# A change to a kernel

A Trainium2 kernel in Tile. Each change is traced through the code before it is run; then its result is given, and at the end why.

## The inputs

From the reference program:

~~~python
D_MODEL = 1024
BATCH = 1
SEQ = 512
DEPTH = 2
N_HEADS = 16
HEAD_DIM = D_MODEL // N_HEADS
D_FF = ((8 * D_MODEL // 3 + 127) // 128) * 128
CONV_WIDTH = 3
Q_BLOCK = 128
N_MIXERS = 2
N_MOD = 6
RMS_EPS = 1e-6
N_SB_LAYERS = (DEPTH + 1) // 2
N_FOX_LAYERS = DEPTH // 2
kernel_name = "hybrid_stickbreak_fox_convffn"
_drawn_inputs = setup_inputs
def setup_inputs(seed: int = 0) -> dict:
    key = jax.random.key(seed)
    ks = jax.random.split(key, 20)
    f32 = jnp.float32
    d, f, h = D_MODEL, D_FF, N_HEADS
    def nrm(k, shape, s):
        return jax.random.normal(k, shape, f32) * s
    return {
        "x": nrm(ks[0], (BATCH, SEQ, d), 1.0),
        "c": nrm(ks[1], (BATCH, d), 1.0),
        "w_mod": nrm(ks[2], (DEPTH, d, N_MOD * d), 0.5 * d ** -0.5),
        "b_mod": nrm(ks[3], (DEPTH, N_MOD * d), 0.02),
        "g_mix_pre": 1.0 + nrm(ks[4], (DEPTH, d), 0.05),
        "g_mix_post": 1.0 + nrm(ks[5], (DEPTH, d), 0.05),
        "w_qkv": nrm(ks[6], (DEPTH, d, 3 * d), d ** -0.5),
        "w_o": nrm(ks[7], (DEPTH, d, d), d ** -0.5),
        "w_fg": nrm(ks[8], (N_FOX_LAYERS, d, h), d ** -0.5),
        "b_fg": 3.0 + nrm(ks[9], (N_FOX_LAYERS, h), 0.5),
        "g_ffn_pre": 1.0 + nrm(ks[10], (DEPTH, d), 0.05),
        "g_ffn_post": 1.0 + nrm(ks[11], (DEPTH, d), 0.05),
        "w_ffn_gate": nrm(ks[12], (DEPTH, d, f), d ** -0.5),
        "w_ffn_up": nrm(ks[13], (DEPTH, d, f), d ** -0.5),
        "w_conv": nrm(ks[14], (DEPTH, CONV_WIDTH, f), CONV_WIDTH ** -0.5),
        "b_conv": nrm(ks[15], (DEPTH, f), 0.02),
        "w_ffn_down": nrm(ks[16], (DEPTH, f, d), f ** -0.5),
    }
def setup_inputs(seed=0):
    import zlib
    import numpy as np
    out = dict(_drawn_inputs(seed))
    spreads = {}
    factors = {'g_ffn_post': 2.927, 'b_conv': 7.668}
    for name, (base, spread) in spreads.items():
        noise = np.random.default_rng([zlib.crc32(name.encode()), seed]).standard_normal(out[name].shape)
        drawn = base * np.exp(spread * noise) if base else spread * noise
        out[name] = __import__('jax').numpy.asarray(drawn.astype(out[name].dtype))
    for name, factor in factors.items():
        out[name] = (out[name] * factor).astype(out[name].dtype)
    return out
~~~

## The kernel

This version passes the check below.

~~~python
from contextlib import ExitStack
import concourse.bass as bass
import concourse.tile as tile
from concourse import mybir
from concourse.masks import make_identity
from concourse._compat import with_exitstack
F32 = mybir.dt.float32
F32R = mybir.dt.float32r
BF16 = mybir.dt.bfloat16
AF = mybir.ActivationFunctionType
ALU = mybir.AluOpType
AX = mybir.AxisListType
P = 128
D = 1024
S = 512
NT = S // P
ND = D // P
NH = 16
HD = 64
NPAIR = NH // 2
F = 2816
NF = F // P
DEPTH = 2
EPS = 1e-6
BIG = 1e30
MULN = 256
NS = 44
RES = 4
UNITS = [[10, 10, 10, 11, 10, 9, 10, 11, 9, 10, 10, 12, 8, 10, 4, 9, 6],
         [18, 12, 12, 12, 12, 12, 13, 12, 12, 12, 11, 9, 10, 10, 4, 9, 5]]
SH_A, SC_A, GT_A, SH_F, SC_F, GT_F = range(6)
@with_exitstack
def trunk(ctx, tc, x, c, w_mod, b_mod, g_mix_pre, g_mix_post, w_qkv, w_o, w_fg, b_fg,
          g_ffn_pre, g_ffn_post, w_gate, w_up, w_conv, b_conv, w_down, out):
    nc = tc.nc
    cst = ctx.enter_context(tc.tile_pool(name="cst", bufs=1))
    sb = ctx.enter_context(tc.tile_pool(name="sb", bufs=1))
    pp = ctx.enter_context(tc.tile_pool(name="pp", bufs=8, space=bass.MemoryType.PSUM))
    dr = ctx.enter_context(tc.tile_pool(name="dr", bufs=1, space=bass.MemoryType.DRAM))
    serial = [0]
    def nm(s):
        serial[0] += 1
        return f"{s}_{serial[0]}"
    def bank(s="b"):
        return pp.tile([P, 512], F32, tag="bank", name=nm(s), bufs=8)
    def slot(s, dt=F32R):
        return sb.tile([P, 512], dt, tag="slot", name=nm(s), bufs=NS)
    def t2(s):
        return sb.tile([P, 512], F32, tag="t2", name=nm(s), bufs=4)
    def t4(s, dt=F32):
        return sb.tile([P, D], dt, tag="t4", name=nm(s), bufs=3)
    def tiny(s, n=1):
        return sb.tile([P, n], F32, tag=f"tiny{n}", name=nm(s), bufs=24)
    def junk(n=512):
        return sb.tile([P, n], BF16, tag=f"junk{n}", name=nm("junk"), bufs=1)
    zid = cst.tile([P, S], F32, name="zid")
    nc.vector.memset(zid, 0.0)
    idn = zid[:, S - P :]
    make_identity(nc, idn)
    onesf = cst.tile([P, P], F32, name="onesf")
    nc.vector.memset(onesf, 1.0)
    ones = cst.tile([P, P], F32R, name="ones")
    nc.vector.tensor_copy(ones, onesf)
    mhalf = cst.tile([P, 1], F32, name="mhalf")
    nc.vector.memset(mhalf, -0.5)
    mask = cst.tile([P, P], F32, name="mask")
    nc.gpsimd.memset(mask, 0.0)
    nc.gpsimd.affine_select(mask, mask, pattern=[[-1, P]], compare_op=ALU.is_ge, fill=BIG, base=0, channel_multiplier=1)
    colA = cst.tile([P, P], F32, name="colA")
    colB = [cst.tile([P, 88], F32, name=f"colB{l}") for l in range(DEPTH)]
    xs = cst.tile([P, NT, D], F32, name="xs")
    csil = cst.tile([P, ND], F32, name="csil")
    rowsA, rowsB, rowsC = t2("rowsA"), t2("rowsB"), t2("rowsC")
    nc.sync.dma_start(rowsC[:ND, :P], c.rearrange("b (r p) -> (b r) p", p=P))
    nc.scalar.dma_start(rowsA[:96, :P], b_mod.rearrange("l (r p) -> (l r) p", p=P))
    nc.scalar.dma_start(rowsA[96:112, :P], g_mix_pre.rearrange("l (r p) -> (l r) p", p=P))
    nc.scalar.dma_start(rowsA[112:, :P], g_ffn_pre.rearrange("l (r p) -> (l r) p", p=P))
    def b_col(l, comp):
        return colA[:, 48 * l + 8 * comp : 48 * l + 8 * comp + 8]
    def g_col(l, comp):
        o = (96 if comp == SC_A else 112) + 8 * l
        return colA[:, o : o + 8]
    def mod_columns():
        ps = bank("pcol")
        nc.tensor.transpose(ps[:, :ND], rowsC[:ND, :P], idn[:ND, :ND])
        nc.scalar.activation(csil, ps[:, :ND], AF.Sigmoid)
        nc.vector.tensor_tensor(csil, csil, ps[:, :ND], op=ALU.mult)
        nc.tensor.transpose(ps[:, 128:256], rowsA[:, :P], idn)
        nc.scalar.copy(colA, ps[:, 128:256])
    def conv_rows():
        for l in range(DEPTH):
            nc.sync.dma_start(rowsB[0:66, P * l : P * l + P], w_conv[l].rearrange("k (r p) -> (k r) p", p=P))
            nc.sync.dma_start(rowsB[66:88, P * l : P * l + P], b_conv[l].rearrange("(r p) -> r p", p=P))
    def conv_columns():
        ps = bank("pcol")
        for l in range(DEPTH):
            nc.tensor.transpose(ps[:, P * l : P * l + 88], rowsB[:88, P * l : P * l + P], idn[:88, :88])
        for l in range(DEPTH):
            nc.vector.tensor_copy(colB[l], ps[:, P * l : P * l + 88])
        yield
    made = {}
    def diagonal(dst, src):
        nc.vector.tensor_tensor_reduce(junk(P), src, idn, 1.0, 0.0, op0=ALU.mult, op1=ALU.add, accum_out=dst)
    def mod_part(l, comp):
        row = comp in (GT_A, GT_F)
        acc = sb.tile([P, D], F32, tag="acc", name=nm("acc"), bufs=1)
        lo_c = comp * D
        if row:
            nc.gpsimd.memset(acc, 0.0)
            nc.sync.dma_start(acc[0:1, :], b_mod[l : l + 1, lo_c : lo_c + D])
        for d in range(ND):
            w = t4("wm")
            nc.sync.dma_start(w, w_mod[l, d * P : (d + 1) * P, lo_c : lo_c + D])
            if d == 0 and not row:
                nc.vector.tensor_scalar(acc, w, csil[:, 0:1], None, op0=ALU.mult)
            else:
                nc.vector.scalar_tensor_tensor(acc, w, csil[:, d : d + 1], acc, op0=ALU.mult, op1=ALU.add)
            yield
        ah = t4("ah", F32R)
        nc.scalar.copy(ah, acc)
        al = t4("al", F32R)
        nc.vector.tensor_tensor(al, acc, ah.bitcast(F32), op=ALU.subtract)
        if row:
            res = sb.tile([P, D], F32, tag="gt", name=nm("gt"), bufs=2)
            gp = t4("gp")
            g = (g_mix_post if comp == GT_A else g_ffn_post)[l]
            nc.sync.dma_start(gp, g.rearrange("(o n) -> o n", o=1).to_broadcast([P, D]))
        else:
            res = cst.tile([P, ND], F32, name=nm("mc"))
        yield
        for h in range(2):
            cs = slice(512 * h, 512 * h + 512)
            ps = bank("pm")
            nc.tensor.matmul(ps, ones, ah[:, cs], start=True, stop=False)
            nc.tensor.matmul(ps, ones, al[:, cs], start=False, stop=True)
            if row:
                nc.vector.tensor_tensor(res[:, cs], ps, gp[:, cs], op=ALU.mult)
            else:
                for j in range(4):
                    diagonal(res[:, 4 * h + j : 4 * h + j + 1], ps[:, j * P : (j + 1) * P])
            yield
        if not row:
            nc.vector.tensor_tensor(res, res, b_col(l, comp), op=ALU.add)
            if comp in (SC_A, SC_F):
                nc.vector.scalar_tensor_tensor(res, res, 1.0, g_col(l, comp), op0=ALU.add, op1=ALU.mult)
        made[l, comp] = res
    class Background:
        def __init__(self, parts):
            self.gens = [mod_part(*p) for p in parts]
        def step(self, n=1):
            while n and self.gens:
                try:
                    next(self.gens[0])
                    n -= 1
                except StopIteration:
                    self.gens.pop(0)
        def finish(self):
            while self.gens:
                self.step()
    def split(hi, lo, src, engine=None):
        nc.scalar.copy(hi, src)
        (engine or nc.vector).tensor_tensor(lo, src, hi.bitcast(F32), op=ALU.subtract)
    def raw(src, inner):
        w = sb.tile([P, 1024], F32, tag="wf", name=nm("wf"), bufs=3)
        v = w.rearrange("p (a b) -> p a b", b=inner)
        nc.sync.dma_start(v, src)
        return w
    def w_tile(src, inner, engine=None):
        w = raw(src, inner)
        hi = sb.tile([P, 1024], F32R, tag="wh", name=nm("wh"), bufs=3)
        lo = sb.tile([P, 1024], F32R, tag="wl", name=nm("wl"), bufs=3)
        split(hi, lo, w, engine)
        return hi, lo
    def w_slots(src, inner, engine=None):
        w = raw(src, inner)
        res = []
        for h in range(2):
            hi, lo = slot("sh"), slot("sl")
            split(hi, lo, w[:, 512 * h : 512 * h + 512], engine)
            res.append((hi, lo))
        return res
    class Stream:
        def __init__(self):
            self.keys, self.fns, self.got, self.at = [], [], {}, 0
        def add(self, key, fn):
            self.keys.append(key)
            self.fns.append(fn)
        def upto(self, i):
            while self.at <= min(i, len(self.keys) - 1):
                self.got[self.keys[self.at]] = self.fns[self.at]()
                self.at += 1
        def need(self, key, ahead=2):
            i = self.keys.index(key)
            self.upto(i + ahead)
            return self.got[key]
    ws = Stream()
    for l in range(DEPTH):
        wq = w_qkv[l].rearrange("(d p) e -> p d e", p=P)
        for p in range(NPAIR):
            vs = [((l, "v", p // 2, i), wq[:, 4 * i : 4 * i + 4, 2 * D + p * P : 2 * D + p * P + 256], 256) for i in range(2) if p % 2 == 0]
            qks = [((l, "qk", p, j), wq[:, :, j * D + p * P : j * D + p * P + P], P) for j in range(2)]
            order = vs + qks if p == 0 else qks + vs
            if l == 0:
                order = ([], qks[1:], qks)[p] if p < 3 else order
            for key, src, inner in order:
                ws.add(key, lambda src=src, inner=inner: w_tile(src, inner, nc.gpsimd))
        for p in range(NPAIR):
            fn = w_tile if p < 3 else w_slots
            ws.add((l, "o", p), lambda fn=fn, l=l, p=p: fn(w_o[l, p * P : (p + 1) * P, :].unsqueeze(1), D, nc.gpsimd))
        for f in range(NF):
            for j, w in enumerate((w_gate, w_up)):
                fn = w_slots if (f, j) == (1, 1) else w_tile
                ws.add((l, "gu", f, j), lambda fn=fn, w=w, l=l, f=f: fn(
                    w[l].rearrange("(d p) e -> p d e", p=P)[:, :, f * P : (f + 1) * P], P))
        for f in range(NF):
            fn = w_tile if f < NF - RES else w_slots
            ws.add((l, "dn", f), lambda fn=fn, l=l, f=f: fn(w_down[l, f * P : (f + 1) * P, :].unsqueeze(1), D))
    def halves(w):
        if isinstance(w, tuple):
            return [(w[0][:, 512 * h : 512 * h + 512], w[1][:, 512 * h : 512 * h + 512]) for h in range(2)]
        return w
    def mm3(ps, lhs, rhs, first, last):
        (ah, al), (bh, bl) = lhs, rhs
        nc.tensor.matmul(ps, ah, bh, start=first, stop=False)
        nc.tensor.matmul(ps, ah, bl, start=False, stop=False)
        nc.tensor.matmul(ps, al, bh, start=False, stop=last)
    def rstd(parts):
        v = tiny("v")
        if len(parts) == 2:
            nc.vector.scalar_tensor_tensor(v, parts[0], EPS, parts[1], op0=ALU.add, op1=ALU.add)
        else:
            nc.vector.tensor_scalar(v, parts[0], EPS, None, op0=ALU.add)
        r = tiny("r")
        nc.gpsimd.tensor_tensor(r, v, mhalf, op=ALU.pow)
        return r
    def square(src, engine=None):
        m = tiny("m")
        if engine is nc.vector:
            nc.vector.tensor_tensor_reduce(junk(), src, src, 1.0 / 1024.0, 0.0, op0=ALU.mult, op1=ALU.add, accum_out=m)
        else:
            nc.scalar.activation(junk(), src, AF.Square, scale=1.0 / 32.0, accum_out=m)
        return m
    def new_ht():
        hi = sb.tile([P, ND, S], F32R, tag="hth", name=nm("hth"), bufs=1)
        lo = sb.tile([P, ND, S], F32R, tag="htl", name=nm("htl"), bufs=1)
        return hi, lo
    def block(ht, d, c0, c1):
        return ht[0][:, d, c0:c1], ht[1][:, d, c0:c1]
    def stats(t, engine=None):
        return rstd([square(xs[:, t, 512 * h : 512 * h + 512], engine if h else None) for h in range(2)])
    def scaled(t, r=None, out=None):
        if r is None:
            r = stats(t)
        if out is None:
            out = sb.tile([P, D], F32, tag="xn", name=nm("xn"), bufs=2)
            out = [out[:, 512 * h : 512 * h + 512] for h in range(2)]
        for h in range(2):
            nc.vector.tensor_scalar(out[h], xs[:, t, 512 * h : 512 * h + 512], r, None, op0=ALU.mult)
        return out
    def modulated(t, xn, ht, gcol, shcol):
        ts_ = slice(t * P, (t + 1) * P)
        for h in range(2):
            ps = bank("pt")
            for j in range(4):
                d = 4 * h + j
                nc.tensor.transpose(ps[:, j * P : (j + 1) * P], xn[h][:, j * P : (j + 1) * P], idn)
            hf = t2("hf")
            for j in range(4):
                d = 4 * h + j
                js = slice(j * P, (j + 1) * P)
                nc.scalar.activation(hf[:, js], ps[:, js], AF.Identity, scale=gcol[:, d : d + 1], bias=shcol[:, d : d + 1])
            hi, lo = (x_[:, 4 * h : 4 * h + 4, ts_] for x_ in ht)
            hf = hf.rearrange("p (b k) -> p b k", b=4)
            (nc.scalar.copy if h else nc.vector.tensor_copy)(hi, hf)
            nc.vector.tensor_tensor(lo, hf, hi.bitcast(F32), op=ALU.subtract)
    def postnorm(t, banks, gt):
        ms, us = [square(b) for b in banks], []
        for h in range(2):
            us.append(t2("u"))
            nc.vector.tensor_tensor(us[h], banks[h], gt[:, 512 * h : 512 * h + 512], op=ALU.mult)
        r = rstd(ms)
        for h in range(2):
            x_ = xs[:, t, 512 * h : 512 * h + 512]
            nc.vector.scalar_tensor_tensor(x_, us[h], r, x_, op0=ALU.mult, op1=ALU.add)
    def proj(l, p, j, ht, scale, res, parts=((0, S),)):
        wh, wl = ws.need((l, "qk", p, j))
        ps = bank("pqk")
        for c0, c1 in parts:
            for d in range(ND):
                ds_ = slice(d * P, (d + 1) * P)
                mm3(ps[:, c0:c1], (wh[:, ds_], wl[:, ds_]), block(ht, d, c0, c1), d == 0, d == ND - 1)
                if c1 - c0 == S or d % 2:
                    yield
        res[p, j] = queries(ps, scale) if j == 0 else keys(ps)
    A, B = slice(0, HD), slice(HD, P)
    def queries(ps, scale):
        res = slot("qa"), slot("qb")
        for x_, own, other in ((res[0], A, B), (res[1], B, A)):
            nc.scalar.activation(x_[own], ps[own], AF.Copy, scale=scale)
            nc.vector.scalar_tensor_tensor(x_[other], ps[own], scale, x_[own].bitcast(F32), op0=ALU.mult, op1=ALU.subtract)
        return res
    def keys(ps):
        res = []
        for own, other in ((A, B), (B, A)):
            hi, lo = slot("kh"), slot("kl")
            nc.gpsimd.memset(lo.bitcast(F32)[other], 0.0)
            nc.scalar.copy(hi[own], ps[own])
            nc.gpsimd.tensor_scalar(hi[other], hi[own].bitcast(F32), 1.0, 1.0, op0=ALU.mult, op1=ALU.mult)
            nc.vector.tensor_tensor(lo[own], ps[own], hi[own].bitcast(F32), op=ALU.subtract)
            res.append((hi, lo))
        return res
    def scores(l, hd, qb, q, k):
        n = (qb + 1) * P
        qs = slice(qb * P, n)
        ps = bank("ps")
        for i in range(2):
            nc.tensor.matmul(ps[:, :n], q[hd][:, qs], k[hd][i][:, :n], start=i == 0, stop=i == 1)
        return ps, n
    def stick(ps, n):
        bt, om = slot("bt", F32), slot("om", F32)
        nc.gpsimd.memset(bt[:, n - 1 : n], 0.0)
        nc.scalar.activation(bt[:, : n - 1], ps[:, : n - 1], AF.Sigmoid)
        nc.scalar.activation(ps[:, :n], ps[:, :n], AF.Sigmoid, scale=-1.0)
        nc.vector.tensor_tensor_scan(om[:, :n][:, ::-1], ps[:, :n][:, ::-1], zid[:, S - n :][:, ::-1], 0.0, op0=ALU.mult, op1=ALU.add)
        (nc.gpsimd if n > MULN else nc.vector).tensor_tensor(bt[:, : n - 1], bt[:, : n - 1], om[:, 1:n], op=ALU.mult)
        return bt
    def fox(ps, qb, cum):
        n = (qb + 1) * P
        t = slot("fx", F32)
        m, s, r = tiny("mx"), tiny("sm"), tiny("rc")
        nc.vector.tensor_tensor_reduce(
            t[:, :n].rearrange("p (b k) -> p b k", k=P), ps[:, :n].rearrange("p (b k) -> p b k", k=P), cum(qb),
            1.0, BIG, op0=ALU.add, op1=ALU.min, accum_out=m)
        nc.scalar.activation(t[:, :n], t[:, :n], AF.Exp, scale=-1.0, bias=m, accum_out=s)
        nc.vector.reciprocal(r, s)
        nc.vector.tensor_scalar(t[:, :n], t[:, :n], r, None, op0=ALU.mult)
        return t
    def transposed(probs):
        res = {}
        for kb in range(NT):
            n = (NT - kb) * P
            ps = bank("pa")
            for qb in range(NT - 1, kb - 1, -1):
                nc.tensor.transpose(ps[:, (qb - kb) * P : (qb - kb + 1) * P], probs[qb][:, kb * P : (kb + 1) * P], idn)
            if kb == 1:
                shared = slot("ah"), slot("al")
            hi, lo = (slot("ah"), slot("al")) if kb in (0, 2) else shared
            o = 384 if kb == 3 else 0
            hi, lo = hi[:, o : o + n], lo[:, o : o + n]
            split(hi, lo, ps[:, :n])
            res[kb] = (hi, lo)
            yield res
    def weighted(h, vt, at, o):
        po = bank("po")
        for kb in range(NT):
            lhs = by_head(vt[h // 4, kb])[:, h % 4, :]
            nc.tensor.matmul(po[:, kb * P :], lhs, at[kb][0], start=kb == 0, stop=False)
            nc.tensor.matmul(po[:, kb * P :], lhs, at[kb][1], start=False, stop=kb == NT - 1)
            yield
        hi, lo, f = o
        own, other = ((A, B), (B, A))[h % 2]
        nc.scalar.copy(f[own], po[other])
        nc.vector.tensor_tensor(f[own], po[own], f[own], op=ALU.add)
        if h % 2:
            split(hi, lo, f)
    def by_head(v):
        return v.rearrange("p (h e) -> p h e", h=4)
    def values(l, g, t, ht, vt):
        w = [ws.need((l, "v", g, i), 2 - i) for i in range(2)]
        ps = bank("pv")
        for d in range(ND):
            c = slice(256 * (d % 4), 256 * (d % 4) + 256)
            mm3(ps[:, :256], block(ht, d, t * P, (t + 1) * P), (w[d // 4][0][:, c], w[d // 4][1][:, c]), d == 0, d == ND - 1)
            if d % 2:
                yield
        keep_values(ps[:, :256], g, t, vt)
    def keep_values(ps, g, t, vt):
        vt[g, t] = slot("v")
        dst = by_head(vt[g, t])
        split(dst[:, :, :HD], dst[:, :, HD:], ps.rearrange("p (h e) -> p h e", h=4))
    def forget(ht):
        w = sb.tile([P, ND * NH], F32, tag="fgw", name="fgw", bufs=1)
        nc.sync.dma_start(w.rearrange("p (d h) -> p d h", h=NH), w_fg[0].rearrange("(d p) h -> p d h", p=P))
        bcol = cst.tile([NH, 1], F32, name="bfg")
        nc.sync.dma_start(bcol, b_fg[0].rearrange("(h o) -> h o", o=1))
        wp = sb.tile([P, ND, 3 * NH], F32R, tag="fgp", name="fgp", bufs=1)
        nc.vector.tensor_copy(wp[:, :, NH : 2 * NH], zid[:, : ND * NH].rearrange("p (d h) -> p d h", h=NH))
        split(wp[:, :, :NH], wp[:, :, 2 * NH :], w.rearrange("p (d h) -> p d h", h=NH))
        ps = bank("pf")
        for d in range(ND):
            for i, h_ in enumerate(block(ht, d, 0, S)):
                nc.tensor.matmul(ps[: 3 * NH, :], wp[:, d, :], h_, start=d + i == 0, stop=d + i == ND)
        f, a, e = t2("f"), t2("a"), t2("e")
        f, a, e = f[:NH, :], a[:NH, :], e[:NH, :]
        nc.scalar.copy(a, ps[2 * NH : 3 * NH, :])
        nc.vector.scalar_tensor_tensor(f, ps[:NH, :], bcol, a, op0=ALU.add, op1=ALU.add)
        nc.vector.scalar_tensor_tensor(a, f, -1.0, f, op0=ALU.mult, op1=ALU.max)
        nc.scalar.activation(e, a, AF.Exp, scale=-1.0)
        nc.scalar.activation(a, e, AF.Ln, bias=1.0)
        nc.vector.scalar_tensor_tensor(f, f, 0.0, a, op0=ALU.min, op1=ALU.subtract)
        nc.vector.tensor_tensor_scan(e, f, f, 0.0, op0=ALU.add, op1=ALU.bypass)
        cd = dr.tile([NH, 2 * S], F32, name="cumd")
        cb, eb = (x_.rearrange("p (b k) -> p b k", k=P) for x_ in (cd, e))
        nc.sync.dma_start(cb[:, 3:6], eb[:, 1:4])
        nc.sync.dma_start(cb[:, 0:3], eb[:, 2::-1])
        nc.sync.dma_start(cb[:, 6:8], eb[:, 1::-1])
        def get(h):
            b = t4("cum").rearrange("p (b k) -> p b k", k=P)
            nc.sync.dma_start(b, cd[h : h + 1, :].rearrange("o (b k) -> o b k", k=P).to_broadcast([P, 8, P]))
            for m in (b[:, 0:6:5], b[:, 6:8]):
                nc.gpsimd.tensor_tensor(m, m, mask.unsqueeze(1).to_broadcast([P, 2, P]), op=ALU.add)
            return lambda qb: (b[:, 7:8], b[:, 2:7:4], b[:, 2::-1], b[:, 2:6])[qb]
        return get
    class Filler:
        def __init__(self, gens):
            self.gens = list(gens)
        def run(self, n):
            while n > 0 and self.gens:
                try:
                    next(self.gens[0])
                    n -= 1
                except StopIteration:
                    self.gens.pop(0)
        def finish(self):
            self.run(1 << 30)
    def drain(g):
        for _ in g:
            pass
    def attention(l, qk, vt, ot, filler, units, bg):
        get = cums_of.get(l)
        late, cums = None, {}
        for h in range(NH + 1):
            p, hd = divmod(h, 2)
            done = [0, 0]
            def fill(n=1):
                done[0] += n
                u = (units[h] * min(done[0], 12) + 11) // 12 - done[1]
                done[1] += u
                filler.run(u)
            if h < NH and hd == 0:
                ot.append((slot("oh"), slot("ol"), slot("of", F32)))
            if get and h < NH:
                for i in range(h, min(h + 2, NH)):
                    if i not in cums:
                        cums[i] = get(i)
            probs, at = {}, None
            turned = transposed(late[0]) if late else None
            for qb in range(NT - 1, -1, -1):
                if h < NH:
                    ps, n = scores(l, hd, qb, qk[p, 0], qk[p, 1])
                    probs[qb] = stick(ps, n) if l % 2 == 0 else fox(ps, qb, cums[h])
                    fill()
                if turned:
                    at = next(turned)
                    fill()
            fill(2)
            if late:
                drain(turned)
                for i, _ in enumerate(weighted(late[1], vt, at, ot[late[1] // 2])):
                    if i % 2:
                        fill()
            fill(12)
            late = (probs, h)
            with tc.high_priority(offset=-100):
                bg.step(3 if h > 1 else 0)
    def begin(vt, qk):
        ht = new_ht()
        w0 = w_mod[0].rearrange("(d p) (c j e) -> p d c j e", p=P, c=6, j=ND)
        def load(j):
            res = []
            for i in range(2):
                w = t4("wm") if i else sb.tile([P, D], F32, tag="xn", name=nm("wm"), bufs=2)
                v = w.rearrange("p (d c e) -> p d c e", d=4, c=2)
                for k in range(2):
                    nc.sync.dma_start(v[:, :, k, :], w0[:, 4 * i : 4 * i + 4, (SH_A, SC_A)[k], j, :])
                res.append(v)
            return res
        def weights(j):
            w = sb.tile([P, 1024], F32, tag="wf", name=nm("wf"), bufs=3)
            rows = w_qkv[0, j * P : (j + 1) * P, :]
            nc.sync.dma_start(w[:, 0:512], rows[:, 2 * D : 2 * D + 512])
            if j:
                scores_weights(j, w)
            return w
        def scores_weights(j, w):
            rows = w_qkv[0, j * P : (j + 1) * P, :]
            nc.sync.dma_start(w[:, 512:768], rows[:, 0:256])
            nc.sync.dma_start(w[:, 768:896], rows[:, D : D + P])
        def parted(w, cs=(slice(0, 896),)):
            hi = sb.tile([P, 1024], F32R, tag="wh", name=nm("wh"), bufs=3)
            lo = sb.tile([P, 1024], F32R, tag="wl", name=nm("wl"), bufs=3)
            for c in cs:
                split(hi[:, c], lo[:, c], w[:, c], nc.gpsimd)
                yield hi, lo
        g1 = cst.tile([P, ND], F32, name="g1")
        cols = cst.tile([P, 4 * ND], F32, name="cols0")
        part, xt, acc, H = {}, {}, [], S // 2
        def gather(j, ds_):
            if 0 in ds_:
                a = slot("acc0", F32)
                part[j] = [slot("acch"), a[:, : 2 * P], a[:, 2 * P :]]
            for d in ds_:
                src = w[j][d // 4][:, d % 4].rearrange("p c e -> p (c e)")
                dst = part[j][1 + d % 2]
                if d < 2:
                    nc.vector.tensor_scalar(dst, src, csil[:, d : d + 1], None, op0=ALU.mult)
                else:
                    nc.vector.scalar_tensor_tensor(dst, src, csil[:, d : d + 1], dst, op0=ALU.mult, op1=ALU.add)
        def narrow(j):
            a, f, odd = part[j]
            nc.vector.tensor_tensor(f, f, odd, op=ALU.add)
            yield
            nc.scalar.copy(a[:, : 2 * P], f)
            yield
            nc.vector.tensor_tensor(a[:, 2 * P :], f, a[:, : 2 * P].bitcast(F32), op=ALU.subtract)
        def sums(j, d0=ND // 2):
            gather(j, range(d0, ND))
            parts = narrow(j)
            if j + 1 < ND:
                w[j + 1] = load(j + 1) if j + 1 not in w else w[j + 1]
                gather(j + 1, range(0, 1))
            for _ in range(2):
                next(parts)
            if j + 1 < ND:
                gather(j + 1, range(1, 3))
            drain(parts)
            if j + 1 < ND:
                gather(j + 1, range(3, 4))
        def total(j):
            a = part[j][0]
            part[j].append(bank("pm"))
            ps = part[j][3][:, : 2 * P]
            nc.tensor.matmul(ps, ones, a[:, : 2 * P], start=True, stop=False)
            nc.tensor.matmul(ps, ones, a[:, 2 * P :], start=False, stop=True)
        def columns(j):
            ps = part[j][3]
            m = cols[:, 4 * j : 4 * j + 4]
            for k in range(2):
                diagonal(m[:, k : k + 1], ps[:, k * P : (k + 1) * P])
            nc.vector.tensor_scalar(m[:, 2:3], m[:, 0:1], b_col(0, SH_A)[:, j : j + 1], None, op0=ALU.add)
            nc.vector.tensor_scalar(m[:, 3:4], m[:, 1:2], g1[:, j : j + 1], g_col(0, SC_A)[:, j : j + 1], op0=ALU.add, op1=ALU.mult)
        def modulate(j, h):
            hf = t2("hf")[:, :H]
            m = cols[:, 4 * j : 4 * j + 4]
            nc.scalar.activation(hf, xt[j // 2, h][:, (j % 2) * H : (j % 2 + 1) * H], AF.Identity, scale=m[:, 3:4], bias=m[:, 2:3])
            hi, lo = block(ht, j, h * H, (h + 1) * H)
            nc.scalar.copy(hi, hf)
            return lo, hf, hi
        def rest(m, engine=None):
            lo, hf, hi = m
            (engine or nc.gpsimd).tensor_tensor(lo, hf, hi.bitcast(F32), op=ALU.subtract)
        def multiply(j, i):
            hi, lo = wq[j]
            if i < NT:
                mm3(acc[i], block(ht, j, i * P, (i + 1) * P), (hi[:, :512], lo[:, :512]), j == 0, j == ND - 1)
            else:
                c = slice(512 + P * (i - NT), 512 + P * (i - NT + 1))
                mm3(acc[i], (hi[:, c], lo[:, c]), block(ht, j, 0, S), j == 0, j == ND - 1)
        def turn(t):
            h = t // 2
            for d in range(ND):
                if t % 2 == 0 and d % 2 == 0:
                    xt[d // 2, h] = bank("pt")
                o = (d % 2) * H + (t % 2) * P
                nc.tensor.transpose(xt[d // 2, h][:, o : o + P], xn[t][d // 4][:, (d % 4) * P : (d % 4 + 1) * P], idn)
        def settle(i, h):
            ps, xt[i, h] = xt[i, h], slot("xt", F32)
            nc.scalar.copy(xt[i, h], ps)
        w, wq = {0: load(0)}, {}
        mod_columns()
        for t in range(NT):
            nc.sync.dma_start(xs[:, t, :], x[0, t * P : (t + 1) * P, :])
        wraw = {0: weights(0)}
        w[1] = load(1)
        scores_weights(0, wraw[0])
        wraw[1] = weights(1)
        w[2] = load(2)
        xn = []
        gather(0, range(ND))
        parts = narrow(0)
        next(parts)
        r = stats(0)
        drain(parts)
        total(0)
        nc.vector.tensor_scalar(g1, b_col(0, SC_A), 1.0, None, op0=ALU.add)
        for t in range(NT):
            n = t + 1
            if n == NT - 1:
                r_ = stats(n, nc.vector)
            xn.append(scaled(t, r, [slot("xn", F32), slot("xn", F32)]))
            if n < NT:
                r = stats(n) if n < NT - 1 else r_
            if t == 0:
                columns(0)
            turn(t)
        m = [modulate(0, 0)]
        first = parted(wraw[0], (slice(0, 512), slice(512, 896)))
        wq[0] = next(first)
        rest(m[0], nc.vector)
        settle(0, 0)
        settle(1, 0)
        gather(1, range(0, 8))
        m.append(modulate(0, 1))
        rest(m[1], nc.vector)
        settle(0, 1)
        next(first)
        settle(2, 0)
        settle(3, 0)
        wq[1] = next(parted(wraw[1]))
        sums(1, 8)
        settle(1, 1)
        settle(2, 1)
        settle(3, 1)
        acc += [bank("pv") for _ in range(7)]
        for j in range(ND):
            n = j + 1
            order, lead = ((4, 6, 0, 1, 2, 3, 5), 2) if j == ND - 1 else (range(7), 1 if j else 4)
            for i in order[:lead]:
                multiply(j, i)
            if n == ND:
                ws.upto(0)
            if n < ND:
                total(n)
                columns(n)
                m = [modulate(n, h) for h in range(2)]
                for m_ in m:
                    rest(m_)
                if n + 1 < ND:
                    sums(n + 1)
                    wraw[n + 1] = weights(n + 1)
                    wq[n + 1] = next(parted(wraw[n + 1]))
            for i in order[lead:]:
                multiply(j, i)
        qk[0, 0] = queries(acc[4], 0.125)
        qk[0, 1] = keys(acc[6])
        ws.upto(1)
        for g in range(2):
            for t in range(NT):
                keep_values(acc[t][:, 256 * g : 256 * g + 256], g, t, vt)
        qk[1, 0] = queries(acc[5], 0.125)
        return ht
    cums_of = {}
    for l in range(DEPTH):
        bg = Background([(l, GT_A), (l, SC_F), (l, SH_F)] if l == 0 else [])
        scale = -0.125 if l % 2 else 0.125
        vt, qk = {}, {}
        if l == 0:
            with tc.manual_schedule(engines={mybir.EngineType.Activation, mybir.EngineType.DVE, mybir.EngineType.Pool}):
                ht = begin(vt, qk)
            conv_rows()
        else:
            drain(values(l, 0, 0, ht, vt))
            ready(2)
            drain(values(l, 0, 1, ht, vt))
            first = proj(l, 0, 0, ht, scale, qk, ((0, 256), (256, 512)))
            for _ in range(4):
                next(first)
            ready(3)
            drain(values(l, 0, 2, ht, vt))
            if l % 2:
                cums_of[l] = forget(ht)
            drain(values(l, 0, 3, ht, vt))
            drain(first)
            drain(proj(l, 0, 1, ht, None, qk))
        banks = {}
        def project(t, ps_):
            ts_ = slice(t * P, (t + 1) * P)
            if t not in banks:
                banks[t] = [bank("po"), bank("po")]
            for p in ps_:
                w = halves(ws.need((l, "o", p), min(2, NPAIR - 1 - p)))
                for h in range(2):
                    mm3(banks[t][h], (ot[p][0][:, ts_], ot[p][1][:, ts_]), w[h], p == 0, p == NPAIR - 1)
                    yield
        gens, ot = [], []
        for p in range(1, NPAIR):
            if (l, p) == (0, 3):
                gens.append(conv_columns())
            gens += [proj(l, p, j, ht, s, qk) for j, s in ((0, scale), (1, None)) if (p, j) not in qk]
            if p % 2 == 0 and (p // 2, 0) not in vt:
                gens += [values(l, p // 2, t, ht, vt) for t in range(NT)]
        gens += [project(t, ps_) for ps_ in (range(3), range(3, 5)) for t in range(2)] + [project(2, range(3))]
        filler = Filler(gens)
        attention(l, qk, vt, ot, filler, UNITS[l], bg)
        filler.finish()
        bg.finish()
        ht = new_ht()
        xn = {}
        def finish_o(t, ps_):
            drain(project(t, ps_))
            postnorm(t, banks[t], made[l, GT_A])
            xn[t] = scaled(t)
        def finish_h(t):
            modulated(t, xn[t], ht, made[l, SC_F], made[l, SH_F])
        finish_o(0, range(5, NPAIR))
        drain(project(3, range(3)))
        finish_o(1, range(5, NPAIR))
        drain(project(2, range(3, 5)))
        finish_h(0)
        finish_o(2, range(5, NPAIR))
        ws.need((l, "gu", 0, 0), 0)
        drain(project(3, range(3, 4)))
        finish_h(1)
        ws.need((l, "gu", 0, 1), 0)
        finish_o(3, range(4, NPAIR))
        bg = Background([(l, GT_F)] + ([(l + 1, c_) for c_ in (SC_A, SH_A, SC_F, SH_F, GT_A)] if l + 1 < DEPTH else []))
        cb = colB[l]
        ys = []
        def gate_up(f, j, ps, c0, c1, ahead=2):
            w = halves(ws.need((l, "gu", f, j), ahead))
            for d in range(ND):
                (wh, wl), ds_ = w[d // 4], slice(d % 4 * P, (d % 4 + 1) * P)
                mm3(ps[:, c0:c1], (wh[:, ds_], wl[:, ds_]), block(ht, d, c0, c1), d == 0, d == ND - 1)
        def conv_act(f, g, u):
            a = t2("cv")
            nc.scalar.activation(a, g, AF.Identity, scale=cb[:, 44 + f : 45 + f], bias=cb[:, 66 + f : 67 + f])
            nc.vector.scalar_tensor_tensor(a[:, 1:], g[:, :-1], cb[:, 22 + f : 23 + f], a[:, 1:], op0=ALU.mult, op1=ALU.add)
            nc.vector.scalar_tensor_tensor(a[:, 2:], g[:, :-2], cb[:, f : f + 1], a[:, 2:], op0=ALU.mult, op1=ALU.add)
            nc.scalar.activation(a, a, AF.Silu)
            nc.vector.tensor_tensor(a, a, u, op=ALU.mult)
            yh, yl = slot("yh"), slot("yl")
            split(yh, yl, a)
            ys.append((yh, yl))
        first = [(bank("pgu"), bank("pgu")) for _ in range(2)]
        gate_up(0, 0, first[0][0], 0, 256)
        finish_h(2)
        gate_up(0, 1, first[0][1], 0, 256)
        gate_up(1, 0, first[1][0], 0, 256, 1)
        finish_h(3)
        gate_up(1, 1, first[1][1], 0, 256, 0)
        gate_up(0, 0, first[0][0], 256, 512, 3)
        gate_up(0, 1, first[0][1], 256, 512, 3)
        conv_act(0, *first[0])
        gate_up(1, 0, first[1][0], 256, 512)
        gate_up(1, 1, first[1][1], 256, 512)
        conv_act(1, *first[1])
        for f in range(2, NF):
            g, u = bank("pgu"), bank("pgu")
            gate_up(f, 0, g, 0, 512)
            gate_up(f, 1, u, 0, 512)
            conv_act(f, g, u)
            bg.step(4)
        bg.finish()
        banks = [[bank("pd"), bank("pd")] for _ in range(NT)]
        def down(f, t, hs=range(2)):
            w = halves(ws.need((l, "dn", f)))
            ts_ = slice(t * P, (t + 1) * P)
            for h in hs:
                mm3(banks[t][h], (ys[f][0][:, ts_], ys[f][1][:, ts_]), w[h], f == 0, f == NF - 1)
        for f in range(NF - RES):
            for t in range(NT):
                down(f, t)
        last = l + 1 == DEPTH
        if not last:
            ht = new_ht()
        def finish_next(t, l=l, xn=xn, ht=ht):
            if l + 1 < DEPTH:
                modulated(t, xn[t], ht, made[l + 1, SC_A], made[l + 1, SH_A])
        for t in range(NT):
            for hs in ((0,), (1,)) if last and t == NT - 1 else (range(2),):
                for f in range(NF - RES, NF):
                    if f == NF - RES // 2 and t > 1 and not last:
                        finish_next(t - 2)
                    down(f, t, hs)
            postnorm(t, banks[t], made[l, GT_F])
            if last:
                for h in range(2):
                    nc.sync.dma_start(out[0, t * P : (t + 1) * P, 512 * h : 512 * h + 512], xs[:, t, 512 * h : 512 * h + 512])
            else:
                xn[t] = scaled(t)
        ready = finish_next
_INS = ["x", "c", "w_mod", "b_mod", "g_mix_pre", "g_mix_post", "w_qkv", "w_o", "w_fg", "b_fg",
        "g_ffn_pre", "g_ffn_post", "w_ffn_gate", "w_ffn_up", "w_conv", "b_conv", "w_ffn_down"]
_OUTS = [((1, S, D), "float32")]
def kernel(**inputs):
    import numpy as _np
    import concourse.bacc as _bacc
    import concourse.tile as _tile
    from concourse import mybir as _mybir
    from concourse.bass_utils import run_bass_kernel_spmd as _run
    nc = _bacc.Bacc("TRN2", target_bir_lowering=False, num_devices=1, dynamic_dma_scratch_size=1024)
    arrays, args = {}, []
    for name in _INS:
        a = _np.ascontiguousarray(inputs[name])
        arrays[f"in_{name}_dram"] = a
        args.append(nc.dram_tensor(f"in_{name}_dram", a.shape, _mybir.dt.from_np(a.dtype), kind="ExternalInput").ap())
    for i, (shape, dtype) in enumerate(_OUTS):
        dt = _mybir.dt.from_np(_np.dtype(dtype))
        args.append(nc.dram_tensor(f"out_{i}_dram", shape, dt, kind="ExternalOutput").ap())
    with _tile.TileContext(nc) as tc:
        with tc.manual_schedule(engines={_mybir.EngineType.PE, _mybir.EngineType.SP}):
            trunk(tc, *args)
    r = _run(nc, [arrays], core_ids=[0])
    return r.results[0]["out_0_dram"]
~~~

## The check

Each version is built for the chip and then run in the instruction-level simulator with its race detector on. The run must end, and the outputs must be finite and agree with the reference within bounds. A version can fail by a data race, a semaphore race, a deadlock, NaN or inf, wrong values, a read of memory that it has not written, or a refusal by the build. The simulator fills memory that was never written with NaN and refuses most reads of bytes that still belong to an earlier tile. Tile gives a tile its slot at its first write; tiles of one tag take their slots in the order in which the code first writes them, while other ready work may be reordered; a deadlock over slots is found when the kernel is built.

## Change 1, to the kernel above

~~~diff
--- before.py
+++ after.py
@@ -316,17 +316,16 @@
         for i in range(2):
             nc.tensor.matmul(ps[:, :n], q[hd][:, qs], k[hd][i][:, :n], start=i == 0, stop=i == 1)
         return ps, n
-    def stick(ps, n):
-        bt, om = slot("bt", F32), slot("om", F32)
+    def stick(ps, n, bt):
+        om = t2("om")
         nc.gpsimd.memset(bt[:, n - 1 : n], 0.0)
         nc.scalar.activation(bt[:, : n - 1], ps[:, : n - 1], AF.Sigmoid)
         nc.scalar.activation(ps[:, :n], ps[:, :n], AF.Sigmoid, scale=-1.0)
         nc.vector.tensor_tensor_scan(om[:, :n][:, ::-1], ps[:, :n][:, ::-1], zid[:, S - n :][:, ::-1], 0.0, op0=ALU.mult, op1=ALU.add)
         (nc.gpsimd if n > MULN else nc.vector).tensor_tensor(bt[:, : n - 1], bt[:, : n - 1], om[:, 1:n], op=ALU.mult)
         return bt
-    def fox(ps, qb, cum):
+    def fox(ps, qb, cum, t):
         n = (qb + 1) * P
-        t = slot("fx", F32)
         m, s, r = tiny("mx"), tiny("sm"), tiny("rc")
         nc.vector.tensor_tensor_reduce(
             t[:, :n].rearrange("p (b k) -> p b k", k=P), ps[:, :n].rearrange("p (b k) -> p b k", k=P), cum(qb),
@@ -335,6 +334,9 @@
         nc.vector.reciprocal(r, s)
         nc.vector.tensor_scalar(t[:, :n], t[:, :n], r, None, op0=ALU.mult)
         return t
+    def packed(hd, rows):
+        both, half = slot("pr", F32), slot("pr", F32) if hd == 0 else rows["half"]
+        return {3: slot("pr", F32), 2: both[:, :384], 0: both[:, 384:], 1: half[:, 256 * hd : 256 * hd + 256], "half": half}
     def transposed(probs):
         res = {}
         for kb in range(NT):
@@ -350,19 +352,16 @@
             split(hi, lo, ps[:, :n])
             res[kb] = (hi, lo)
             yield res
-    def weighted(h, vt, at, o):
+    def weighted(p, vt, ats, o):
         po = bank("po")
         for kb in range(NT):
-            lhs = by_head(vt[h // 4, kb])[:, h % 4, :]
-            nc.tensor.matmul(po[:, kb * P :], lhs, at[kb][0], start=kb == 0, stop=False)
-            nc.tensor.matmul(po[:, kb * P :], lhs, at[kb][1], start=False, stop=kb == NT - 1)
+            vs = [by_head(vt[p // 2, kb])[:, h % 4, :] for h in (2 * p, 2 * p + 1)]
+            for i, (lo_v, lo_a) in enumerate(((0, 0), (0, 1), (1, 0))):
+                for v, at, own in zip(vs, ats, (A, B)):
+                    nc.tensor.matmul(po[own, kb * P :], v[:, (A, B)[lo_v]], at[kb][lo_a],
+                                     start=kb + i == 0, stop=kb + i == NT + 1)
             yield
-        hi, lo, f = o
-        own, other = ((A, B), (B, A))[h % 2]
-        nc.scalar.copy(f[own], po[other])
-        nc.vector.tensor_tensor(f[own], po[own], f[own], op=ALU.add)
-        if h % 2:
-            split(hi, lo, f)
+        split(*o, po)
     def by_head(v):
         return v.rearrange("p (h e) -> p h e", h=4)
     def values(l, g, t, ht, vt):
@@ -428,7 +427,7 @@
             pass
     def attention(l, qk, vt, ot, filler, units, bg):
         get = cums_of.get(l)
-        late, cums = None, {}
+        late, cums, ats, rows = None, {}, [], None
         for h in range(NH + 1):
             p, hd = divmod(h, 2)
             done = [0, 0]
@@ -438,17 +437,17 @@
                 done[1] += u
                 filler.run(u)
             if h < NH and hd == 0:
-                ot.append((slot("oh"), slot("ol"), slot("of", F32)))
+                ot.append((slot("oh"), slot("ol")))
             if get and h < NH:
                 for i in range(h, min(h + 2, NH)):
                     if i not in cums:
                         cums[i] = get(i)
-            probs, at = {}, None
+            probs, at, rows = {}, None, packed(hd, rows)
             turned = transposed(late[0]) if late else None
             for qb in range(NT - 1, -1, -1):
                 if h < NH:
                     ps, n = scores(l, hd, qb, qk[p, 0], qk[p, 1])
-                    probs[qb] = stick(ps, n) if l % 2 == 0 else fox(ps, qb, cums[h])
+                    probs[qb] = stick(ps, n, rows[qb]) if l % 2 == 0 else fox(ps, qb, cums[h], rows[qb])
                     fill()
                 if turned:
                     at = next(turned)
@@ -456,9 +455,11 @@
             fill(2)
             if late:
                 drain(turned)
-                for i, _ in enumerate(weighted(late[1], vt, at, ot[late[1] // 2])):
-                    if i % 2:
+                ats.append(at)
+                if len(ats) == 2:
+                    for _ in weighted(late[1] // 2, vt, ats, ot[late[1] // 2]):
                         fill()
+                    ats = []
             fill(12)
             late = (probs, h)
             with tc.high_priority(offset=-100):
~~~

### Trace

1. Hunks, in order.
 - `stick`: takes `bt` as an argument; `om` moves from tag `slot` (44) to `t2` (4).
 - `fox`: takes `t`.
 - `packed`: packs four probability rows into `slot` tiles; `half` is shared by a head pair.
 - `weighted`: handles a pair, three products per head, both heads in one `po` bank; `of` is gone.
 - `attention`: `ot` has two tiles per pair; `ats` keeps the even head's `at` until the odd head's is ready.
 - `UNITS`, `NS` and the 8 banks are unchanged.

2. `packed` indices. Row 3 is 512 wide, row 2 is `both[:, :384]`, row 0 is `both[:, 384:]` (128), and row 1 is `half[:, 256*hd : 256*hd+256]`. With n = 512, 384, 256, 128 every `[:, :n]` fits exactly. For `transposed`, row qb is read at columns kb*P with kb <= qb, all written. At h=16 `packed` creates tiles that nobody writes, so they take no slot. At h=0 `rows` is None but hd is 0, so `rows["half"]` is not evaluated. Indices are sound.

3. `om` on `t2`. At layer 0 `rowsB` holds one of four until `conv_columns`; three rotate. Each `om` dies at its own multiply. `forget`'s three tiles die before layer 1's attention, and `fox` has no `om`. No cycle here.

4. `weighted` numerics. `v[:, A]` holds the high part, `v[:, B]` the low. The products are hi·hi, hi·lo, lo·hi; the former lo·lo is dropped, which is negligible. Outputs are `po[A]` (partitions 0-63) and `po[B]` (64-127), which are different quadrants. Per half, `start` is true only at kb=0, i=0 over all 512 columns, and `stop` at kb=3, i=2 (sum 5 = NT+1). The Trainium skill's PSUM page says a first matmul clears flags only in the quadrants it writes, so B's start leaves A's bits alone. Head parity still places even heads at A and odd at B.

5. Is a float32r output at partition 64 legal? The TensorE page allows an output slice at 32j as a column tile. The PSUM page remarks that float32r forces col_grp, yet clearing follows written quadrants. No printed rule refuses it; a small risk remains. `split(*o, po)` reads PSUM once per instruction, on ScalarE and VectorE, which is legal.

6. Does holding two heads' `at` fit 44 slots with a fixed PE order? `at` takes 6 slots per head (kb 3 shares kb 1's). Layer 0, h=12: `ot` pairs 0-4 = 10, `qk[6]` 6, `vt` groups 2 and 3 = 8, two `at` 12, probabilities 6: 42. It fits. Earlier trips are lighter.

7. Layer 1, filler positions. Projections for p=1..7 are 7·16 = 112 units and values 3·16 = 48, so 160. Then `project(0, range(3))` 6, `project(1, range(3))` 6, the two `range(3,5)` 8, reaching 180; then `project(2, range(3))`. Cumulative `UNITS[1]`: 157 after h=12, 167 after h=13, 171 after h=14, 180 after h=15, 185 after h=16. So `project(2)` begins exactly in h=16.

8. Weight slots. `need((l,"o",p), min(2, 7-p))` runs two ahead; o3 and later are `w_slots`, 4 slots each. `project(0, range(3,5))` at p=4 fetches o6 during h=15, so o3..o6 hold 16 slots. They are still needed for tokens 2 and 3 after attention.

9. Does h=15 itself get through? At its start: `ot` 14, `qk[7]` second half 3, `vt` 4, o3 and o4 8, head 14 rows 3 = 32. Adding head 15's row 3, kb 0's pair, o5, `both` and kb 1's pair gives 42. o6 wants 4, so two wait. PE goes on: kb 2's transposes free head 14's `both`, and the qb=0 scores free three `qk` slots. Everything then places, and the kb 3 transposes free row 3. This trip passes.

10. State entering h=16, layer 1:
 - `ot` pairs 0-6: 14.
 - `vt` group 3: 4.
 - o3..o6: 16.
 - head 14's `at`, held in `ats` because only one head is there: 6.
 - head 15's row 3, `both`, `half`: 3.

 Total 43 of 44. Formerly head 14's `at` was consumed in h=15 by its own `weighted`.

 Banks: `banks[0]` and `banks[1]` hold 4 of 8.

11. h=16, fills by `(5*d + 11)//12`: d=1 gives 1, d=2 gives 1, d=3 gives 2. PE order is fixed by `manual_schedule(engines={PE, SP})`: kb 0, project(2) first half, kb 1, kb 2, project(2) second half, kb 3.
 - kb 0 transposes: its `hi` takes slot 44; its `lo` waits, so its bank stays.
 - unit 181 opens a fifth project bank.
 - kb 1 transposes: `half` is freed, kb 0's `lo` takes it, and kb 0's bank is released. Slots 44.
 - kb 2 transposes: `both` is freed, kb 1's `hi` takes it. Slots 44; kb 1's `lo` waits, so kb 1's bank stays. kb 2 wants two slots, so its bank stays.
 - unit 182 opens the sixth project bank. Banks: 6 + kb 1 + kb 2 = 8.
 - kb 3 transposes need a ninth bank.

12. Can anything break this? Row 3 is freed only by the kb 3 transpose, which waits for a bank. The kb 1 and kb 2 banks wait for slots. Head 14's `at` is freed only by `weighted`, which PE issues after kb 3. `ot`, `vt` and the weights are read by still later PE instructions. `project`'s banks close only after attention. Moving copies earlier on ACT or DVE creates no slot, and o6's first writes precede these in tag order. The cycle is closed.

13. At h=16 units 154-159 are still `project(1, range(3,5))` during the transposes, so four banks remain free, row 3 is released, and kb 0 of `weighted` frees five more slots. Only layer 1 locks.

14. Weighing: the numerics and indices hold. The slot-and-bank cycle at layer 1, h=16 does not depend on timing, since PE order and per-tag order are fixed. The margin is one slot, so a miscount is the main doubt, followed by a refusal of the partition-64 float32r output. The forecast is a deadlock found at build.

Verdict before the run: it deadlocks (chance of passing: 22 in 100).

### Result

The version deadlocked.

~~~text
DeadlockException: Deadlock detected!
Tile wh_2116_9373 (needed by I-9375, InstTensorCopy from kernel.py::161) is waiting for a slot of tag 'wh' of pool 'sb' (bufs=3); all of that tag's slots are held by wh_1878_8544, wh_1915_8654, wh_1944_8773.
Tile wf_2144_9470 (needed by I-9471, InstDMACopy from kernel.py::166) is waiting for a slot of tag 'wf' of pool 'sb' (bufs=3); all of that tag's slots are held by wf_2059_9164, wf_2115_9371, wf_2122_9407.
Tile al_2051_9106 (needed by I-9108, InstTensorTensor from kernel.py::162) is waiting for a slot of tag 'slot' of pool 'sb' (bufs=44); all of that tag's slots are held by ah_2010_8987, ah_2022_9021, ah_2034_9051, ah_2045_9092, ah_2050_9105, al_2011_8988, al_2023_9022, al_2035_9052, al_2046_9093, oh_1389_6673, oh_1465_6942, oh_1549_7287, oh_1631_7582, oh_1715_7930, oh_1797_8225, oh_1881_8558, ol_1390_6674, ol_1466_6943, ol_1550_7288, ol_1632_7583, ol_1716_7931, ol_1798_8226, ol_1882_8559, pr_2004_8968, sh_1958_8812, sh_1960_8816, sh_1964_8832, sh_1966_8836, sh_2013_8993, sh_2015_8997, sh_2029_9 [cut]
Tile pa_2055_9119 (needed by I-9120, InstMatmult from kernel.py::346) is waiting for a slot of tag 'bank' of pool 'pp' (bufs=8); all of that tag's slots are held by pa_2049_9101, pa_2052_9109, po_1941_8769, po_1942_8770, po_1968_8846, po_1969_8847, po_2047_9096, po_2048_9097.
If the tiles on a line above must be live at the same time, raise bufs= for their tag or give some of them another tag.
  line 791, in kernel: with _tile.TileContext(nc) as tc:
~~~

## Trying a fix

Steps 10 to 12 found it: al_2051 is kb 1's lo, pa_2055 is kb 3's bank, pr_2004 is head 15's row 3, and po_2047 and po_2048 are `project(2)`'s early banks. Any positive last entry of `UNITS[1]` opens them; zero leaves them to `filler.finish()`.

~~~diff
--- before.py
+++ after.py
@@ -28,5 +28,5 @@
 RES = 4
 UNITS = [[10, 10, 10, 11, 10, 9, 10, 11, 9, 10, 10, 12, 8, 10, 4, 9, 6],
-         [18, 12, 12, 12, 12, 12, 13, 12, 12, 12, 11, 9, 10, 10, 4, 9, 5]]
+         [18, 12, 12, 12, 12, 12, 13, 12, 12, 12, 11, 9, 10, 10, 4, 9, 0]]
 SH_A, SC_A, GT_A, SH_F, SC_F, GT_F = range(6)
 @with_exitstack
~~~

Four project banks leave four for kb 0 to 3, so row 3 frees and kb 1's lo takes its slot. kb 2 still waits, but `po` has a bank and `weighted`'s kb 0 frees four slots or more. `project(2)` then opens the fifth and sixth project banks before `postnorm`, as formerly. The slot margin stays thin, and the partition-64 output and the new sums have not been run yet; a pass is likely. Chance of passing: 84 in 100.

The patched version was refused by the build.

~~~text
DOES NOT COMPILE: (Matmult: I-1145)Source Kernel "kernel:"File "kernel.py",line 361 [INTERNAL_ERROR] [NCC_IXCG864] ISA check failed
 6# 0x000055EAA90EB59B in bin/walrus_driver
[cut]
~~~

### A second try, on top of the first

The first fault is gone: the build no longer reports the slot and bank cycle, and a second fault that it hid now shows. The back end fails its ISA check at line 361, the matmul in `weighted`. For the odd head `own` is `B`, so a float32r product is written to `po[64:128]`. The Trainium skill's PSUM page says that float32r forces col_grp over all columns, which likely leaves no room for an output at partition 64; the message names no field. `forget` writes 48 rows from partition 0 and passed in the first kernel, so the start rather than the width is the likely fault. A repair can start both heads' outputs at partition 0. One bank per head with the full 128-column stationary does so, and the halves meet in a `t2` tile, leaving slots unchanged.

~~~diff
--- before.py
+++ after.py
@@ -354,13 +354,16 @@
             yield res
     def weighted(p, vt, ats, o):
-        po = bank("po")
+        pos = [bank("po"), bank("po")]
         for kb in range(NT):
             vs = [by_head(vt[p // 2, kb])[:, h % 4, :] for h in (2 * p, 2 * p + 1)]
-            for i, (lo_v, lo_a) in enumerate(((0, 0), (0, 1), (1, 0))):
-                for v, at, own in zip(vs, ats, (A, B)):
-                    nc.tensor.matmul(po[own, kb * P :], v[:, (A, B)[lo_v]], at[kb][lo_a],
-                                     start=kb + i == 0, stop=kb + i == NT + 1)
+            for i in range(2):
+                for v, at, po in zip(vs, ats, pos):
+                    nc.tensor.matmul(po[:, kb * P :], v, at[kb][i], start=kb + i == 0, stop=kb + i == NT)
             yield
-        split(*o, po)
+        f = t2("of")
+        for po, own, other in zip(pos, (A, B), (B, A)):
+            nc.scalar.copy(f[own], po[other])
+            nc.vector.tensor_tensor(f[own], po[own], f[own], op=ALU.add)
+        split(*o, f)
     def by_head(v):
         return v.rearrange("p (h e) -> p h e", h=4)
~~~

Every float32r output now starts at partition 0, in shapes that the first kernel already built. The new risk is one more bank. In layer 1's last trip four project banks, kb 2's bank and two `po` make seven of eight. In layer 0 `project(2)` opens late in `weighted`, reaching eight once the transposes' banks are free. `f` takes one rotating `t2` tile. Slots stay as in the build that closed, so a pass is likely. Chance of passing: 87 in 100.

The patched version passed the check.

The run confirms that the slot cycle and the ISA refusal are gone; the patched version was not run on a chip. The patch cures both. It gives up the overlap of `project(2)` with layer 1's last transposes, and in `weighted` the three half-width products per head and the two half-width outputs in one bank.

"Any positive last entry of `UNITS[1]` opens them" is false: 1 to 4 open one bank at most before kb 3's transposes. No run tried a last entry between 0 and 5, so none shows that zero is needed.

## Why change 1 failed

Two rules decide the case. Tiles of one tag are placed in first-write order, which is the check's rule, and an instruction queued behind a waiting one on PE cannot free what that one waits for. Before the change `weighted` ran once per head, so head 14's six slots were free before h=16, when the filler opened its fifth and sixth project banks.

The second fault was the form of the product. The back end refused a float32r matmul whose stationary was narrowed to 64 columns and whose output, for the odd head, began at partition 64. The start is the likely fault. The Trainium skill's PSUM page says that these matmuls force the column group, and the patch removed both the width and the start, so the patch alone does not separate them, but `forget`'s 48 rows from partition 0 passed. Before the change each product used the full 128 columns from partition 0, and only ScalarE and VectorE joined the halves.

On a chip. The build stops while the instructions are being ordered, so no program exists and nothing reaches a chip.

The trace in hindsight. Steps 10 to 12 decided the first result: 43 slots on entry, then kb 1's lo and kb 3's bank.

Step 13 is false in "units 154-159 are still `project(1, range(3,5))`": layer 0's filler reaches that generator for 154-157, and 158-159 belong to `project(2, range(3))`. Only 154 and 155 fall among the transposes, so its conclusion stands.

Step 5 saw the second fault as "a small risk", and step 14 ranked it next after the miscount. The deadlock hid it, since ordering comes before the back end's ISA check, and the second run showed it. The dropped lo·lo product of step 4 was never run to values: the patched version uses the full stationary again and so computes that product.

To carry over. When a change holds one head's tiles until the next head is done, recount the tag and the PSUM banks at the last trip, where prefetched weights and open accumulators also sit, and check whether the instruction that would free them is queued behind the one that waits. A build that stops there has not yet reached the back end's ISA check: keep each doubt about a matmul's output open until the back end has accepted it.
